# A change to a kernel

A Trainium2 kernel in raw Bass. Each change is traced through the code before it is run; then its result is given, and at the end why.

## The inputs

From the reference program:

~~~python
D_MODEL = 1024
BATCH = 1
SEQ = 1024
DEPTH = 2
DEC_BATCH = 1
DEC_SEQ = 32
PAST_LEN = 128
CHUNK = 64
N_MIXERS = 2
N_LAYERS_A = (DEPTH + 1) // 2
N_LAYERS_B = DEPTH // 2
A_HEADS = 16
A_HEAD_DIM = D_MODEL // A_HEADS
A_KV_HEADS = 4
A_GROUP = A_HEADS // A_KV_HEADS
IDX_HEADS = 8
IDX_DIM = 64
TOPK_MAX = 256
A_QBLOCK = CHUNK
A_Q_COLS = A_HEADS * A_HEAD_DIM
A_KV_COLS = A_KV_HEADS * A_HEAD_DIM
IDX_Q_COLS = IDX_HEADS * IDX_DIM
A_SPLITS = (A_Q_COLS, A_Q_COLS + A_KV_COLS, A_Q_COLS + 2 * A_KV_COLS,
            A_Q_COLS + 2 * A_KV_COLS + IDX_Q_COLS, A_Q_COLS + 2 * A_KV_COLS + IDX_Q_COLS + IDX_DIM)
A_IN_COLS = A_SPLITS[-1] + IDX_HEADS
IDX_SCALE = IDX_DIM ** -0.5 * IDX_HEADS ** -0.5
B_HEADS = 8
B_HEAD_DIM = D_MODEL // (2 * B_HEADS)
B_QBLOCK = 128
B_IN_COLS = 3 * B_HEADS * 2 * B_HEAD_DIM
D_FF = -(-8 * D_MODEL // (3 * 256)) * 256
PLE_DIM = 256
ALPHA = (2 * DEPTH) ** 0.25
BETA = (8 * DEPTH) ** -0.25
LN_EPS = 1e-5
_drawn_inputs = setup_inputs
def setup_inputs(seed: int = 0) -> dict:
    key = jax.random.key(seed)
    ks = jax.random.split(key, 24)
    n = jax.random.normal
    f32 = jnp.float32
    return {
        'x_prompt': n(ks[0], (BATCH, SEQ, D_MODEL), f32),
        'x_sample': n(ks[1], (DEC_BATCH, DEC_SEQ, D_MODEL), f32),
        'cache_a_k': n(ks[2], (N_LAYERS_A, DEC_BATCH, PAST_LEN, A_KV_HEADS, A_HEAD_DIM), f32),
        'cache_a_v': n(ks[3], (N_LAYERS_A, DEC_BATCH, PAST_LEN, A_KV_HEADS, A_HEAD_DIM), f32),
        'cache_a_kidx': n(ks[4], (N_LAYERS_A, DEC_BATCH, PAST_LEN, IDX_DIM), f32),
        'cache_b_k': n(ks[5], (N_LAYERS_B, DEC_BATCH, PAST_LEN, B_HEADS, 2 * B_HEAD_DIM), f32),
        'cache_b_v': n(ks[6], (N_LAYERS_B, DEC_BATCH, PAST_LEN, B_HEADS, 2 * B_HEAD_DIM), f32),
        'p_prompt': n(ks[7], (DEPTH, BATCH, SEQ, PLE_DIM), f32),
        'p_sample': n(ks[8], (DEPTH, DEC_BATCH, DEC_SEQ, PLE_DIM), f32),
        'a_w_in': n(ks[9], (N_LAYERS_A, D_MODEL, A_IN_COLS), f32) * D_MODEL ** -0.5,
        'a_w_out': n(ks[10], (N_LAYERS_A, A_Q_COLS, D_MODEL), f32) * (A_Q_COLS ** -0.5 * BETA),
        'b_w_in': n(ks[11], (N_LAYERS_B, D_MODEL, B_IN_COLS), f32) * D_MODEL ** -0.5,
        'b_lambda': n(ks[12], (N_LAYERS_B, 4, B_HEAD_DIM), f32) * 0.1,
        'b_subln': 1.0 + 0.02 * n(ks[13], (N_LAYERS_B, 2 * B_HEAD_DIM), f32),
        'b_w_out': n(ks[14], (N_LAYERS_B, 2 * B_HEADS * B_HEAD_DIM, D_MODEL), f32) * ((2 * B_HEADS * B_HEAD_DIM) ** -0.5 * BETA),
        'ffn_w13': n(ks[15], (DEPTH, D_MODEL, 2 * D_FF), f32) * D_MODEL ** -0.5,
        'ffn_w2': n(ks[16], (DEPTH, D_FF, D_MODEL), f32) * (D_FF ** -0.5 * BETA),
        'ple_w_proj': n(ks[17], (DEPTH, PLE_DIM, D_MODEL), f32) * (PLE_DIM ** -0.5 * BETA),
        'ple_w_gate': n(ks[18], (DEPTH, D_MODEL, D_MODEL), f32) * D_MODEL ** -0.5,
        'ln_gain': 1.0 + 0.02 * n(ks[19], (DEPTH, 2, D_MODEL), f32),
        'ln_bias': 0.02 * n(ks[20], (DEPTH, 2, D_MODEL), f32),
    }
def setup_inputs(seed=0):
    import zlib
    import numpy as np
    out = dict(_drawn_inputs(seed))
    spreads = {}
    factors = {}
    for name, (base, spread) in spreads.items():
        noise = np.random.default_rng([zlib.crc32(name.encode()), seed]).standard_normal(out[name].shape)
        drawn = base * np.exp(spread * noise) if base else spread * noise
        out[name] = __import__('jax').numpy.asarray(drawn.astype(out[name].dtype))
    for name, factor in factors.items():
        out[name] = (out[name] * factor).astype(out[name].dtype)
    return out
~~~

## The kernel

This version passes the check below. Parts that the changes do not touch are left out, as marked.

~~~python
import math
from contextlib import ExitStack
import concourse.bass as bass
from concourse import mybir
ALU = mybir.AluOpType
ACT = mybir.ActivationFunctionType
F32 = mybir.dt.float32
F32R = mybir.dt.float32r
P = 128
D = 1024
KC = D // P
SEQ, NEW, PAST = 1024, 32, 128
TOK = SEQ + NEW
PIECES = 3
TP = TOK // PIECES
QT = SEQ // P
SAMPLE = QT
CHUNK = 64
KV = 4
IDXH, IDXD = 8, 64
TOPK, TOPK_SAMPLE = 256, (PAST + NEW) // 4
BH = 8
DFF = 2816
PLE = 256
DEPTH = 2
LIMIT = 99
ALPHA = (2 * DEPTH) ** 0.25
EPS = 1e-5
BIG = 1.0e30
BARRED = -3.0e38
TAKEN = -3.3e38
TAKEN_BELOW = -3.2e38
# ... lines 33 to 39 left out
VNEW, VCACHE = QT, QT + 1
# ... lines 41 to 54 left out
    for name, passes, slots in phases:
# ... lines 56 to 59 left out
PLAN = ring_plan()
def turn(phase, i, u):
    base, slots = PLAN[phase]
    s = slots[u]
    return s, i * slots.count(s) + (base[s] + slots[:u].count(s))
def load_unit(c, sp, phase, i, u, parts, kc):
    s, n = turn(phase, i, u)
    sp.wait_ge(c.split[s], 2 * n + 2)
    for dst, src in parts:
        sp.dma_start(dst(c.w_raw[s][:, 0:kc]), src).then_inc(c.loaded[s], 32 // len(parts))
def whole(t):
# ... lines 71 to 87 left out
def await_piece(c, eng, phase, i, u, t, sem, before):
    if t < PIECES - 1:
        eng.wait_ge(sem, 2 * before + t + 1)
    else:
        s, n = turn(phase, i, u)
        eng.wait_ge(c.used[s], n + 2)
# ... lines 94 to 100 left out
def unit_product(c, out, s, kc, xh, xl, t, cols=P):
    return product(c, out, [((c.w_hi[s][:, k, 0:cols], c.w_lo[s][:, k, 0:cols]),
                             (xh[:, k, piece(t)], xl[:, k, piece(t)])) for k in range(kc)])
def piece(t):
    return slice(TP * t, TP * t + TP)
def bank(c, b, n=512):
    return c.psum[:, 512 * b:512 * b + n]
def load_x(c):
# ... lines 109 to 117 left out
    s_c, s_l = c.sem("const_steps"), c.sem("lambda_steps")
    x = c.dram["x_prompt"].rearrange("b (t p) d -> (b t) p d", p=P)
    def sync(sp):
# ... lines 121 to 131 left out
        sp.wait_ge(s_t, 4 + 4 * 3 + 2)
        sp.dma_start(nat[0:NEW, 0], c.dram["x_sample"].rearrange("b t d -> (b t) d")).then_inc(s_tail, 16)
    def pool(g):
# ... lines 135 to 144 stand in the diff
                       allow_small_or_imprecise_dtypes=True).then_inc(s_c, 1)
        for s in range(4):
            g.sem_inc(c.split[s], 2)
    def tensor(pe):
# ... lines 149 to 155 stand in the diff
                for b in (0, 1):
                    pe.wait_ge(s_lo, 4 * i + 2 * j + b + 1)
                    for k in range(4):
                        mm = nc.tensor.transpose(bank(c, 2 * j + b)[:, P * k:P * k + P],
                                                 nat[:, j, P * (4 * b + k):P * (4 * b + k) + P], c.ident[:, :])
                    mm.then_inc(s_t, 1)
        pe.wait_ge(s_tail, 16)
        for k in range(KC):
            mm = nc.tensor.transpose(bank(c, 4)[:, NEW * k:NEW * k + NEW], nat[0:NEW, 0, P * k:P * k + P],
                                     c.ident[0:NEW, 0:NEW])
        mm.then_inc(s_t, 1)
        pe.wait_ge(s_par, 80)
        nc.tensor.transpose(bank(c, 5)[:, 0:66], par[:, :], c.ident[0:66, 0:66]).then_inc(s_t, 1)
# ... lines 169 to 183 left out
    def vector(v):
        v.sem_inc(s_lo, 4)
        for g2 in (0, 1):
# ... lines 187 to 190 left out
        with v.Fori(0, 4) as i:
            for j in (0, 1):
                for bk, (ks, ts), b in places(i, j):
                    v.wait_ge(s_hi, 4 * i + 2 * j + b + 1)
                    nc.vector.tensor_tensor(c.x_lo[:, ks, ts], bank(c, bk).rearrange("p (k t) -> p k t", k=4),
                                            c.x_hi[:, ks, ts].bitcast(F32), ALU.subtract).then_inc(s_lo, 1)
        v.wait_ge(s_hi, 17)
        nc.vector.tensor_tensor(c.x_lo[:, :, SEQ:TOK], bank(c, 4, KC * NEW).rearrange("p (k t) -> p k t", k=KC),
                                c.x_hi[:, :, SEQ:TOK].bitcast(F32), ALU.subtract).then_inc(s_lo, 1)
        v.wait_ge(s_t, 22)
        nc.vector.tensor_copy(c.params[:, :], bank(c, 5, 66)).then_inc(s_lo, 1)
# ... lines 202 to 208 stand in the diff
        for m in (0, 1):
            nc.vector.tensor_tensor_reduce(lamp[:, :], lam[:, P * m:P * m + 64], lam[:, P * m + 64:P * m + P],
                                           1.0, 0.0, ALU.mult, ALU.add, lsum[:, m:m + 1]).then_inc(s_l, 1)
            v.wait_ge(s_l, m + 1)
        v.wait_ge(s_l, 3)
        nc.vector.tensor_tensor(c.neg_lam[:, :], lsum[:, 3:4], lsum[:, 2:3], ALU.subtract).then_inc(s_l, 1)
# ... lines 215 to 217 left out
def index_projection(c):
# ... lines 219 to 230 left out
    s_kw, s_nt, s_nat = c.sem("kiw_copied"), c.sem("kiw_transposed"), c.sem("kiw_nat_done")
# ... lines 232 to 303 left out
def selection(c):
# ... lines 305 to 311 left out
        at = P * (QT - 1 - t) if t < QT else (SEQ - P) - 32
# ... lines 313 to 325 left out
    def scalar(act):
        for n, (t, h) in enumerate(work):
            L = keys_of(t)
# ... lines 329 to 333 left out
    def vector(v):
        for t in (0, 1):
            L = keys_of(t)
# ... lines 337 to 343 left out
        for n, (t, h) in enumerate(work):
            L = keys_of(t)
# ... lines 346 to 354 left out
        for t in ranked:
            L = keys_of(t)
# ... lines 357 to 377 left out
def attention(c, kind):
    nc = c.nc
    A = kind == "A"
    name = "attn" + kind
    passes = KV if A else BH
    steps = [(g2, t) for g2 in ((0, 1) if A else (0,)) for t in range(QT + 1)]
    N = len(steps)
    no = c.phase_no
    at = c.bias_bytes if A else 0
    def place(nm, shape, dt, size=None):
        nonlocal at
        t = c.at(nm + kind, shape, dt, at)
        n = 4
        for x in shape[1:]:
            n *= x
        at += -(-n // 32) * 32
        return t
# ... lines 395 to 401 stand in the diff
    v_nat = None if A else place("v_nat", [P, 9, P], F32)
    if not A:
        dist = place("dist", [P, SEQ + PAST + NEW], F32)
# ... lines 405 to 412 stand in the diff
    s_piece, s_phi, s_plo = S("pieces"), S("pieces_hi"), S("pieces_lo")
    s_nt, s_nhi, s_nlo = S("rows_transposed"), S("rows_hi"), S("rows_done")
    s_cache, s_out = S("cache_loaded"), S("rows_stored")
    s_s, s_t, s_nb, s_exp, s_norm = S("logits"), S("logits_read"), S("row_max"), S("exp_done"), S("probs_ready")
    s_small, s_cleared = S("small_steps"), S("max_cleared")
    s_pt, s_pthi, s_ptlo = S("probs_transposed"), S("probsT_hi"), S("probsT_lo")
    s_o, s_oe = S("outputs"), S("outputs_read")
    s_dist, s_iota = S("dist_scaled"), S("dist_counted")
    per = 2 if A else 4
    def blocks(t):
        return list(range(t + 1)) if t < QT else [VCACHE, VNEW]
    def groups(t):
        b = blocks(t)
        return [b[j:j + per] for j in range(0, len(b), per)]
    first_group, g = [], 0
    for _, t in steps:
        first_group.append(g)
        g += len(groups(t))
    GROUPS = g
    wd = 64 if A else P
# ... lines 433 to 439 stand in the diff
        def weights(start, width, at):
            return w[:, :, start:][:, :, bass.ds(at, width)]
        with sp.Fori(0, passes) as i:
            head, pair = sp.snap(i * wd), sp.snap(i * 2 * P)
            if A:
                load_unit(c, sp, name, i, 0, [(lambda x: x[:, :, 0:64], weights(1024, 64, head)),
# ... lines 446 to 454 stand in the diff
            g.wait_ge(c.phase_over, 3 * no)
            nc.gpsimd.iota(dist[:, 0:SEQ], pattern=[[-1, SEQ]], base=SEQ - P, channel_multiplier=1,
                           allow_small_or_imprecise_dtypes=True).then_inc(s_iota, 1)
            nc.gpsimd.iota(dist[:, SEQ:], pattern=[[-1, PAST + NEW]], base=NEW, channel_multiplier=1,
                           allow_small_or_imprecise_dtypes=True).then_inc(s_iota, 1)
        with g.Fori(0, passes) as i:
# ... lines 461 to 469 stand in the diff
        def row_group(i, n, src, tiles, extra=None):
            b = bank(c, 4 + n % 2)
            if n >= 2:
                pe.wait_ge(s_nlo, (ROWGROUPS + 1) * i + n + 1)
            for j, t in enumerate(tiles):
                cols = P if t < QT else NEW
                mm = nc.tensor.transpose(b[0:cols, P * j:P * j + P], src[:, P * t:P * t + cols], c.ident[:, :])
            if extra is not None:
                mm = nc.tensor.transpose(b[:, P:2 * P], extra[:, :], c.ident[:, :])
            mm.then_inc(s_nt, 1)
        def logits(i, s):
            g2, t = steps[s]
            L, q = keys_of(t), first_query(t)
            parts = [(0, P, TOK), (P, NEW, SEQ)] if t == SAMPLE else [(a, min(512, L - a), a) for a in range(0, L, 512)]
            for m in (0, 1):
                if s > 0:
                    pe.wait_ge(s_t, i * 2 * N + 2 * (s - 1) + m + 1 + 1)
                rows = slice(64 * m, 64 * m + 64)
                for a, n, key in parts:
                    o = c.psum[:, 1024 * m + a:1024 * m + a + n]
# ... lines 490 to 570 stand in the diff
            nc.scalar.activation(q_hi[:, piece(t)], bank(c, unit_banks[u][t], TP), ACT.Copy,
                                 scale=c.q_scale[:, g2:g2 + 1] if A else 0.125).then_inc(s_phi, 1)
        def exps(i, s):
            g2, t = steps[s]
            L = keys_of(t)
            act.wait_ge(s_nb, i * N + s + 1)
            for m in (0, 1):
                sigma = 2.0 ** (-(2 * g2 + m + 1) / 2) if A else 1.0
# ... lines 579 to 591 stand in the diff
                                         ACT.Copy).then_inc(s_pthi, 1)
                else:
                    e = width * len(gr)
                    nc.scalar.activation(pt_hi[:, sl, 0:e], b[:, 0:e], ACT.Copy).then_inc(s_pthi, 2)
        with act.Fori(0, passes) as i:
            head = act.snap(i * wd)
            act.wait_ge(s_nlo, (ROWGROUPS + 1) * i + 1)
            if A:
                act.dma_start(kc_nat[:, 0:64], columns(c.dram["cache_a_k"], head)).then_inc(s_cache, 16)
                act.dma_start(kc_nat[:, 64:128], columns(c.dram["cache_a_v"], head)).then_inc(s_cache, 16)
# ... lines 602 to 647 stand in the diff
            else:
                outs = [(c.dram["new_b_k_prompt"], c.dram["new_b_k_sample"], k_nat, 0), (c.dram["new_b_v_prompt"], c.dram["new_b_v_sample"], v_nat, 0)]
            for big, small, rows, o in outs:
                act.dma_start(big[0, 0].rearrange("(t p) h d -> p t (h d)", p=P)[:, :, bass.ds(head, wd)],
                             rows[:, 0:QT, o:o + wd]).then_inc(s_out, 16)
# ... lines 653 to 665 stand in the diff
            v.wait_ge(s_phi, 9 * i + n + 1)
            nc.vector.scalar_tensor_tensor(out=q_lo[:, piece(t)], in0=bank(c, unit_banks[u][t], TP),
                                           scalar=c.q_scale[:, g2:g2 + 1] if A else 0.125,
                                           in1=q_hi[:, piece(t)].bitcast(F32), op0=ALU.mult,
                                           op1=ALU.subtract).then_inc(s_plo, 1)
        def read_logits(i, s):
            g2, t = steps[s]
            L, sl = keys_of(t), s % 3
            for m in (0, 1):
                v.wait_ge(s_s, i * 2 * N + 2 * s + m + 1)
# ... lines 676 to 688 left out
            nc.vector.tensor_tensor(stat[:, sl, 2:4], stat[:, sl, 0:2], neg, ALU.mult).then_inc(s_nb, 1)
        def normalise(i, s):
            g2, t = steps[s]
            L, sl = keys_of(t), s % 3
            v.wait_ge(s_exp, i * 2 * N + 2 * s + 2)
            nc.vector.reciprocal(stat[:, sl, 6:8], stat[:, sl, 4:6]).then_inc(s_small, 1)
            v.wait_ge(s_small, (i * N + s) * (1 if A else 3) + 1)
            p0, p1 = prob[:, sl, 0, 0:L], prob[:, sl, 1, 0:L]
            if A:
                nc.vector.tensor_scalar(p0, p0, stat[:, sl, 6:7], None, ALU.mult)
                nc.vector.tensor_scalar(p1, p1, stat[:, sl, 7:8], None, ALU.mult).then_inc(s_norm, 1)
            else:
                nc.vector.tensor_tensor(stat[:, sl, 7:8], stat[:, sl, 7:8], c.neg_lam[:, :], ALU.mult).then_inc(s_small, 1)
                v.wait_ge(s_small, (i * N + s) * 3 + 2)
                nc.vector.tensor_scalar(p1, p1, stat[:, sl, 7:8], None, ALU.mult).then_inc(s_small, 1)
# ... lines 704 to 716 stand in the diff
                    nc.vector.tensor_tensor(pt_lo[0:NEW, sl, width:2 * width], b[0:NEW, width:2 * width],
                                            pt_hi[0:NEW, sl, width:2 * width].bitcast(F32),
                                            ALU.subtract).then_inc(s_ptlo, 1)
                else:
# ... lines 721 to 729 stand in the diff
                    ins = nc.vector.tensor_copy(c.o_col[64 * m:64 * m + 64, bass.ds(2 * i + g2, 1), q:q + w_],
                                                c.psum[64:128, e - w_:e].rearrange("p (a t) -> p a t", a=1))
            else:
                ins = nc.vector.tensor_copy(c.o_col[:, bass.ds(i, 1), q:q + w_],
                                            c.psum[:, ob + P - w_:ob + P].rearrange("p (a t) -> p a t", a=1))
            ins.then_inc(s_oe, 1)
        v.sem_inc(s_t, 1)
        v.sem_inc(s_ptlo, 1)
        v.sem_inc(s_oe, 1)
        v.sem_inc(s_nlo, 1)
        if not A:
# ... lines 741 to 743 left out
            v.wait_ge(s_dist, 1)
            nc.vector.memset(dist[0:64, SEQ - CHUNK:SEQ], BIG).then_inc(s_dist, 1)
            v.wait_ge(s_dist, 2)
# ... lines 747 to 781 stand in the diff
                                                    k_hi[0:64, TOK:KEYCOLS].bitcast(F32), ALU.subtract)
# ... lines 783 to 809 stand in the diff
            else:
                nc.vector.tensor_scalar(dist[:, :], dist[:, :], 0.5, None, ALU.mult).then_inc(s_dist, 1)
                v.wait_ge(s_dist, i + 4)
    return sync, pool, tensor, scalar, vector
def out_projection(c, kind):
    nc = c.nc
    name = "out" + kind
    o_hi = c.at("o_hi" + kind, [P, KC, TOK], F32R, 0)
    o_lo = c.at("o_lo" + kind, [P, KC, TOK], F32R, 33792)
    sq = c.at("o_sq" + kind, [P, KC, TP], F32, 67584)
    rr = c.at("o_rr" + kind, [P, KC, TP], F32, 0)
    S = lambda n: c.sem(n + kind)
    s_hi, s_lo, s_p, s_y = S("o_hi_done"), S("o_lo_done"), S("out_pieces"), S("out_added")
    if kind == "B":
        s_sq, s_ms, s_sd, s_rs = S("o_squares"), S("o_mean_sq"), S("o_root"), S("o_scaled")
    w = (c.dram["a_w_out"] if kind == "A" else c.dram["b_w_out"])[0].rearrange("(k p) n -> p k n", p=P)
    heads8 = c.psum[:, :].rearrange("p (h n) -> p h n", h=8)[:, :, 0:TP]
    def sync(sp):
        with sp.Fori(0, 4) as i:
            for u in (0, 1):
                load_unit(c, sp, name, i, u, [(whole, w[:, :, bass.ds(2 * P * i + P * u, P)])], KC)
# ... lines 831 to 834 left out
    def tensor(pe):
        if kind == "B":
# ... lines 837 to 843 stand in the diff
                s = unit_ready(c, pe, name, i, u)
                for t in range(PIECES):
# ... lines 846 to 849 left out
    def scalar(act):
        if kind == "B":
            for t in range(PIECES):
                if t > 0:
# ... lines 854 to 860 stand in the diff
    def vector(v):
        if kind == "B":
            for t in range(PIECES):
                o = c.o_col[:, :, piece(t)]
                v.wait_ge(s_sd, t + 1)
                nc.vector.reciprocal(rr[:, :, :], rr[:, :, :]).then_inc(s_rs, 1)
                v.wait_ge(s_rs, 3 * t + 1)
                nc.vector.tensor_tensor(o, o, rr[:, :, :], ALU.mult).then_inc(s_rs, 1)
                v.wait_ge(s_rs, 3 * t + 2)
                nc.vector.tensor_scalar(o, o, c.rms_gain[:, :], None, ALU.mult).then_inc(s_rs, 1)
        for t in range(PIECES):
            v.wait_ge(s_hi, t + 1)
            nc.vector.tensor_tensor(o_lo[:, :, piece(t)], c.o_col[:, :, piece(t)], o_hi[:, :, piece(t)].bitcast(F32),
                                    ALU.subtract).then_inc(s_lo, 1)
# ... lines 875 to 889 left out
def layer_norm(c, layer, which):
    nc = c.nc
    tag = f"_{layer}{which}"
    sq = [c.at(f"ln_sq{j}{tag}", [P, KC, TP], F32, 11264 * j) for j in (0, 1)]
# ... lines 894 to 897 left out
    s_mean, s_d, s_sq, s_var, s_sd, s_r, s_full, s_hi, s_lo = c.ln_sems
# ... lines 899 to 909 left out
    def tensor(pe):
        for t in range(PIECES):
            for k in range(KC):
                mm = nc.tensor.matmul(bank(c, t, TP), c.mean_d[:, :], c.o_col[:, k, piece(t)],
# ... lines 914 to 960 left out
def ffn(c, layer):
# ... lines 962 to 967 left out
    S = lambda n: c.sem(n + tag)
    s_pn, s_pt, s_ph, s_pl = S("p_loaded"), S("p_transposed"), S("p_hi_done"), S("p_lo_done")
# ... lines 970 to 1144 left out
def store_y(c):
    nc = c.nc
    rows = c.at("y_rows", [P, 4, D], F32, 32768)
    s_t, s_c, s_s = c.sem("y_transposed"), c.sem("y_copied"), [c.sem(f"y_stored{j}") for j in range(4)]
# ... lines 1149 to 1156 left out
    def tensor(pe):
        for t in range(QT + 1):
            n = P if t < QT else NEW
            for b in (0, 1):
# ... lines 1161 to 1163 left out
                for j in range(4):
                    mm = nc.tensor.transpose(bank(c, k % 8)[0:n, P * j:P * j + P],
# ... lines 1166 to 1187 left out
def program(nc, drams):
    with ExitStack() as ctx:
# ... lines 1190 to 1192 left out
        c.sem = lambda n: ctx.enter_context(nc.semaphore(n))
        def sb(n, shape, dt=F32):
            return ctx.enter_context(nc.sbuf_tensor(n, shape, dt))
        c.x_rows = c.dram["x_prompt"].rearrange("b t d -> (b t) d")
        c.psum = ctx.enter_context(nc.psum_tensor("psum", [P, 8 * 512], F32))
        c.x_hi, c.x_lo = sb("x_hi", [P, KC, TOK], F32R), sb("x_lo", [P, KC, TOK], F32R)
        c.o_col = sb("o_col", [P, KC, TOK])
# ... lines 1200 to 1207 stand in the diff
        c.end = nc.sbuf_usable_end
        c.base = (nc.sbuf_base + 63) // 64 * 64
        arena = sb("arena", [P, (c.end - c.base) // 4 - 16])
        c.at = lambda n, shape, dt, off: nc.alloc_sbuf_tensor_at(n, shape, dt, offset=c.base + off)
        bias_cols = bias_at(QT) + PAST + NEW
# ... lines 1213 to 1217 left out
        c.bias = c.at("bias", [P, bias_cols], F32, 0)
# ... lines 1219 to 1273 left out
~~~

## The check

Each version is built for the chip and then run in the instruction-level simulator with its race detector on. The run must end, and the outputs must be finite and agree with the reference within bounds. A version can fail by a data race, a semaphore race, a deadlock, NaN or inf, wrong values, a read of memory that it has not written, or a refusal by the build. The simulator fills memory that was never written with NaN and refuses most reads of bytes that still belong to an earlier tile.

## Change 1, to the kernel above

~~~diff
--- before.py
+++ after.py
@@ -135,10 +135,9 @@
         nc.gpsimd.memset(c.zeros[:, :], 0.0).then_inc(s_c, 1)
         nc.gpsimd.memset(c.ident[:, :], 0.0).then_inc(s_c, 1)
         nc.gpsimd.memset(c.mean_d[:, :], 1.0 / D).then_inc(s_c, 1)
-        nc.gpsimd.memset(c.mean_p[:, :], 1.0 / P).then_inc(s_c, 1)
         nc.gpsimd.memset(c.eps[:, :], EPS).then_inc(s_c, 1)
         nc.gpsimd.memset(c.neg_one[:, :], -1.0).then_inc(s_c, 1)
-        g.wait_ge(s_c, 6)
+        g.wait_ge(s_c, 5)
         nc.gpsimd.affine_select(out=c.ident[:, :], in_=c.ident[:, :], compare_op=ALU.not_equal, fill=1.0,
                                 base=0, pattern=[[-1, P]], channel_multiplier=1).then_inc(s_c, 1)
         nc.gpsimd.iota(c.dist[:, :], pattern=[[-1, SEQ]], base=SEQ - P, channel_multiplier=1,
@@ -149,7 +148,7 @@
         for s in range(4):
             pe.sem_inc(c.used[s], 1)
         pe.sem_inc(s_t, 4)
-        pe.wait_ge(s_c, 7)
+        pe.wait_ge(s_c, 6)
         with pe.Fori(0, 4) as i:
             for j in (0, 1):
                 pe.wait_ge(s_nat[j], 16 * i + 16)
@@ -202,7 +201,7 @@
         v.wait_ge(s_lo, 22)
         nc.vector.tensor_scalar(c.rms_gain[:, :], c.params[:, 64:65], 1.0 - LAMBDA_INIT, None,
                                 ALU.mult).then_inc(s_lo, 1)
-        v.wait_ge(s_c, 8)
+        v.wait_ge(s_c, 7)
         nc.vector.scalar_tensor_tensor(out=c.dist[:, :], in0=c.dist[:, :], scalar=-1.0, in1=c.dist[:, :],
                                        op0=ALU.mult, op1=ALU.max).then_inc(s_lo, 1)
         v.wait_ge(s_par, 80)
@@ -395,7 +394,7 @@
     q_hi, q_lo = place("q_hi", [P, TOK], F32R), place("q_lo", [P, TOK], F32R)
     k_hi, k_lo = place("k_hi", [P, KEYCOLS], F32R), place("k_lo", [P, KEYCOLS], F32R)
     v_hi, v_lo = place("v_hi", [P, VBLK, P], F32R), place("v_lo", [P, VBLK, P], F32R)
-    slots = 2 if A else 3
+    slots = 3
     pt_hi, pt_lo = place("pt_hi", [P, slots, 512], F32R), place("pt_lo", [P, slots, 512], F32R)
     kc_nat = place("k_cache", [P, P], F32)
     vc_nat = kc_nat if A else place("v_cache", [P, P], F32)
@@ -405,8 +404,8 @@
     stat = place("stat", [P, 3, 10], F32)
     p_at = at
     prob = place("prob", [P, 3, 2, SEQ], F32)
-    k_col = c.at("k_col" + kind, [P, TOK], F32, p_at)
-    v_col = k_col if A else c.at("v_colB", [P, TOK], F32, p_at + 8192)
+    v_col = c.at("v_col" + kind, [P, TOK], F32, p_at)
+    k_col = v_col if A else c.at("k_colB", [P, TOK], F32, p_at + 8192)
     k_nat = c.at("k_nat" + kind, [P, 9, P], F32, p_at + 16384)
     assert c.base + at <= c.end, (c.base + at, c.end)
     S = lambda n: c.sem(n + kind)
@@ -433,7 +432,8 @@
     def columns(a, at):
         return a[0, 0].rearrange("s h d -> s (h d)")[:, bass.ds(at, wd)]
     LOS = 9 if A else 6
-    unit_banks = [[0, 1, 2], [3, 6, 7], [0, 1, 2]]
+    turn_banks = (4, 5, 7)
+    unit_banks = [[0, 1, 2], [3, 6, 7], [0, 1, 2 if A else 6]]
     ROWGROUPS = 3 if A else 6
     w = (c.dram["a_w_in"] if A else c.dram["b_w_in"])[0].rearrange("(k p) n -> p k n", p=P)
     def sync(sp):
@@ -446,9 +446,10 @@
                                               (lambda x: x[:, :, 64:128], weights(1280, 64, head))], KC)
                 load_unit(c, sp, name, i, 1, [(whole, weights(0, P, pair))], KC)
             else:
-                load_unit(c, sp, name, i, 0, [(whole, weights(0, P, head))], KC)
-                load_unit(c, sp, name, i, 1, [(whole, weights(D, P, head))], KC)
-            load_unit(c, sp, name, i, 2, [(whole, weights(P, P, pair) if A else weights(2 * D, P, head))], KC)
+                v_at, k_at = sp.snap(i * P + 2 * D), sp.snap(i * P + D)
+                load_unit(c, sp, name, i, 0, [(whole, weights(0, P, v_at))], KC)
+                load_unit(c, sp, name, i, 1, [(whole, weights(0, P, k_at))], KC)
+            load_unit(c, sp, name, i, 2, [(whole, weights(P, P, pair) if A else weights(0, P, (i + BH) * P - D))], KC)
         sp.wait_ge(s_out, 64 * passes)
     def pool(g):
         if not A:
@@ -461,9 +462,9 @@
             for u in range(3):
                 split_unit(c, g, name, i, u, KC)
     def tensor(pe):
-        def unit(i, u):
+        def unit(i, u, pieces=range(PIECES)):
             s = unit_ready(c, pe, name, i, u)
-            for t in range(PIECES):
+            for t in pieces:
                 o = bank(c, unit_banks[u][t], TP)
                 last = unit_product(c, o, s, KC, c.x_hi, c.x_lo, t)
                 piece_done(c, last, t, s_piece, s)
@@ -490,81 +491,78 @@
                     last = product(c, o, [((q_hi[rows, q:q + P], q_lo[rows, q:q + P]),
                                            (k_hi[rows, key:key + n], k_lo[rows, key:key + n]))])
                 last.then_inc(s_s, 1)
-        def output(i, s):
-            g2, t = steps[s]
-            gs, ob = groups(t), bank(c, 6 + s % 2)
-            pe.wait_ge(s_norm, i * N + s + 1)
-            pr = prob[:, s % 3]
-            def turn_over(j):
-                n = first_group[s] + j
-                if n >= 2:
-                    pe.wait_ge(s_ptlo, i * GROUPS + n - 2 + 1 + 1)
-                b = bank(c, 4 + n % 2)
-                for x, blk in enumerate(gs[j]):
-                    key = P * (per * j + x)
-                    w_ = NEW if blk == VNEW else P
-                    for m in range(2 if A else 1):
-                        col = P * ((2 * x + m) if A else x)
-                        mm = nc.tensor.transpose(b[0:w_, col:col + P], pr[:, m, key:key + w_], c.ident[:, :])
-                mm.then_inc(s_pt, 1)
-            def multiply(j):
-                n = first_group[s] + j
-                pe.wait_ge(s_ptlo, i * GROUPS + n + 1 + 1)
-                sl = n % slots
-                width = 2 * P if A else P
-                for x, blk in enumerate(gs[j]):
-                    r = slice(0, NEW if blk == VNEW else P)
-                    cols = slice(width * x, width * x + width)
-                    first, lastb = (j == 0 and x == 0), (j == len(gs) - 1 and x == len(gs[j]) - 1)
-                    trio = ((v_hi, pt_hi), (v_hi, pt_lo), (v_lo, pt_hi))
-                    for k, (vv, pp) in enumerate(trio):
-                        mm = nc.tensor.matmul(ob[:, 0:width], vv[r, blk, :], pp[r, sl, cols],
-                                              start=(first and k == 0), stop=(lastb and k == 2))
-                return mm
-            turn_over(0)
-            for j in range(len(gs)):
-                if j + 1 < len(gs):
-                    turn_over(j + 1)
-                if j == 0 and s >= 2:
-                    pe.wait_ge(s_oe, i * N + s - 2 + 1 + 1)
-                mm = multiply(j)
-            mm.then_inc(s_o, 1)
+        def turn_over(i, s, j):
+            t = steps[s][1]
+            n = first_group[s] + j
+            if n >= 3:
+                pe.wait_ge(s_ptlo, i * GROUPS + n - 3 + 1 + 1)
+            b = bank(c, turn_banks[n % 3])
+            for x, blk in enumerate(groups(t)[j]):
+                key = P * (per * j + x)
+                w_ = NEW if blk == VNEW else P
+                for m in range(2 if A else 1):
+                    col = P * ((2 * x + m) if A else x)
+                    mm = nc.tensor.transpose(b[0:w_, col:col + P], prob[:, s % 3, m, key:key + w_], c.ident[:, :])
+            mm.then_inc(s_pt, 1)
+        def multiply(i, s, j):
+            gs = groups(steps[s][1])
+            n = first_group[s] + j
+            pe.wait_ge(s_ptlo, i * GROUPS + n + 1 + 1)
+            sl, o = n % slots, 512 * 6
+            width = 2 * P if A else P
+            for x, blk in enumerate(gs[j]):
+                r = slice(0, NEW if blk == VNEW else P)
+                cols = slice(width * x, width * x + width)
+                first, lastb = (j == 0 and x == 0), (j == len(gs) - 1 and x == len(gs[j]) - 1)
+                trio = ((v_hi, pt_hi), (v_hi, pt_lo), (v_lo, pt_hi))
+                for k, (vv, pp) in enumerate(trio):
+                    mm = nc.tensor.matmul(c.psum[:, o:o + width], vv[r, blk, :], pp[r, sl, cols],
+                                          start=(first and k == 0), stop=(lastb and k == 2))
+            return mm
         with pe.Fori(0, passes) as i:
             pe.wait_ge(s_t, i * 2 * N + 1)
             unit(i, 0)
             pe.wait_ge(s_oe, i * N + 1)
-            unit(i, 1)
+            unit(i, 1, (0, 1))
             pe.wait_ge(s_ptlo, i * GROUPS + 1)
-            if A:
-                pe.wait_ge(s_cache, 32 * i + 32)
-                pe.wait_ge(s_phi, 9 * i + 3)
-                row_group(i, 0, k_col, range(0, 4))
-                row_group(i, 1, k_col, range(4, 8))
-                row_group(i, 2, k_col, [QT], kc_nat)
-            else:
-                pe.wait_ge(s_plo, LOS * i + 3)
-                unit(i, 2)
-                pe.wait_ge(s_cache, 32 * i + 32)
+            pe.wait_ge(s_phi, 9 * i + 3)
+            row_group(i, 0, v_col, range(0, 4))
+            row_group(i, 1, v_col, range(4, 8))
+            unit(i, 1, (2,))
+            pe.wait_ge(s_cache, 32 * i + 32)
+            row_group(i, 2, v_col, [QT], kc_nat if A else None)
+            if not A:
+                unit(i, 2, (0, 1))
                 pe.wait_ge(s_phi, 9 * i + 6)
-                row_group(i, 0, k_col, range(0, 4))
-                row_group(i, 1, k_col, range(4, 8))
-                row_group(i, 2, k_col, [QT], kc_nat)
-                pe.wait_ge(s_phi, 9 * i + 9)
-                row_group(i, 3, v_col, range(0, 4))
-                row_group(i, 4, v_col, range(4, 8))
-                row_group(i, 5, v_col, [QT])
-            pe.wait_ge(s_plo, LOS * i + 6)
-            pe.wait_ge(s_nlo, (ROWGROUPS + 1) * i + ROWGROUPS + 1 + 1)
-            for s in range(N):
+                row_group(i, 3, k_col, range(0, 4))
+                row_group(i, 4, k_col, range(4, 8))
+                pe.wait_ge(s_plo, LOS * i + 2)
+                unit(i, 2, (2,))
+                row_group(i, 5, k_col, [QT], kc_nat)
+            pe.wait_ge(s_plo, LOS * i + 5)
+            for s in range(N + 2):
+                if s == 2:
+                    pe.wait_ge(s_plo, LOS * i + 6)
+                    pe.wait_ge(s_nlo, (ROWGROUPS + 1) * i + ROWGROUPS + 1 + 1)
                 if A and s == QT + 1:
                     pe.wait_ge(s_t, i * 2 * N + 2 * s + 1)
                     unit(i, 2)
                     pe.wait_ge(s_plo, LOS * i + 9)
-                logits(i, s)
+                n = len(groups(steps[s - 2][1])) if s >= 2 else 0
                 if s >= 2:
-                    output(i, s - 2)
-            output(i, N - 2)
-            output(i, N - 1)
+                    pe.wait_ge(s_norm, i * N + s - 2 + 1)
+                for j in range(min(2, n)):
+                    turn_over(i, s - 2, j)
+                if s < N:
+                    logits(i, s)
+                if s >= 3:
+                    pe.wait_ge(s_oe, i * N + s - 3 + 1 + 1)
+                for j in range(n):
+                    if j + 2 < n:
+                        turn_over(i, s - 2, j + 2)
+                    mm = multiply(i, s - 2, j)
+                if n:
+                    mm.then_inc(s_o, 1)
     def scalar(act):
         def q_piece(i, n, t, u, g2):
             await_piece(c, act, name, i, u, t, s_piece, 3 * i + u)
@@ -579,13 +577,13 @@
                 nc.scalar.activation(prob[:, s % 3, m, 0:L], prob[:, s % 3, m, 0:L], ACT.Exp,
                                      bias=stat[:, s % 3, 2 + m:3 + m], scale=sigma,
                                      accum_out=stat[:, s % 3, 4 + m:5 + m]).then_inc(s_exp, 1)
-        def transposed(i, s):
-            g2, t = steps[s]
-            for j, gr in enumerate(groups(t)):
+        def transposed(i, s, some):
+            t = steps[s][1]
+            for j, gr in list(enumerate(groups(t)))[some]:
                 n = first_group[s] + j
                 act.wait_ge(s_pt, i * GROUPS + n + 1)
                 width = (2 * P if A else P)
-                sl, b = n % slots, bank(c, 4 + n % 2)
+                sl, b = n % slots, bank(c, turn_banks[n % 3])
                 if t == SAMPLE:
                     nc.scalar.activation(pt_hi[:, sl, 0:width], b[:, 0:width], ACT.Copy).then_inc(s_pthi, 1)
                     nc.scalar.activation(pt_hi[0:NEW, sl, width:2 * width], b[0:NEW, width:2 * width],
@@ -602,46 +600,51 @@
             else:
                 act.dma_start(kc_nat[:, :], columns(c.dram["cache_b_k"], head)).then_inc(s_cache, 16)
                 act.dma_start(vc_nat[:, :], columns(c.dram["cache_b_v"], head)).then_inc(s_cache, 16)
-            if A:
-                for t in range(PIECES):
-                    await_piece(c, act, name, i, 0, t, s_piece, 3 * i)
-                    b = unit_banks[0][t]
-                    nc.scalar.activation(k_col[:, piece(t)], bank(c, b, TP), ACT.Copy)
-                    src = c.psum[0:64, 512 * b:512 * b + TP]
-                    nc.scalar.activation(k_hi[0:64, piece(t)], src, ACT.Copy)
-                    nc.scalar.activation(k_hi[64:128, piece(t)], src, ACT.Copy).then_inc(s_phi, 1)
-                for t in range(PIECES):
-                    q_piece(i, 3 + t, t, 1, 0)
-            else:
-                for t in range(PIECES):
-                    q_piece(i, t, t, 0, 0)
-                for t in range(PIECES):
-                    await_piece(c, act, name, i, 1, t, s_piece, 3 * i + 1)
-                    nc.scalar.activation(k_col[:, piece(t)], bank(c, unit_banks[1][t], TP), ACT.Copy)
-                    nc.scalar.activation(k_hi[:, piece(t)], bank(c, unit_banks[1][t], TP), ACT.Copy).then_inc(s_phi, 1)
-                for t in range(PIECES):
-                    await_piece(c, act, name, i, 2, t, s_piece, 3 * i + 2)
-                    nc.scalar.activation(v_col[:, piece(t)], bank(c, unit_banks[2][t], TP), ACT.Copy).then_inc(s_phi, 1)
-            act.wait_ge(s_cache, 32 * i + 32)
-            act.wait_ge(s_nt, ROWGROUPS * i + 1)
-            nc.scalar.activation(v_hi[:, VCACHE, :], vc_nat[:, :], ACT.Copy).then_inc(s_nhi, 1)
-            for n in range(ROWGROUPS):
+            def rows(n):
                 b = bank(c, 4 + n % 2)
                 act.wait_ge(s_nt, ROWGROUPS * i + n + 1)
-                if n == 2:
+                if n == 0:
+                    nc.scalar.activation(v_hi[:, VCACHE, :], vc_nat[:, :], ACT.Copy).then_inc(s_nhi, 1)
+                if n == ROWGROUPS - 1:
                     if A:
                         nc.scalar.activation(k_hi[0:64, TOK:KEYCOLS], b[0:64, P:2 * P], ACT.Copy)
                         ins = nc.scalar.activation(k_hi[64:128, TOK:KEYCOLS], b[0:64, P:2 * P], ACT.Copy)
                     else:
                         ins = nc.scalar.activation(k_hi[:, TOK:KEYCOLS], b[:, P:2 * P], ACT.Copy)
-                if A or n >= 3:
-                    r = n % 3
-                    if r < 2:
-                        ins = nc.scalar.activation(v_hi[:, 4 * r:4 * r + 4, :], b.rearrange("p (t d) -> p t d", t=4), ACT.Copy)
-                    else:
-                        ins = nc.scalar.activation(v_hi[0:NEW, VNEW, :], b[0:NEW, 0:P], ACT.Copy)
-                if A or n >= 2:
+                if n < 2:
+                    ins = nc.scalar.activation(v_hi[:, 4 * n:4 * n + 4, :], b.rearrange("p (t d) -> p t d", t=4), ACT.Copy)
+                elif n == 2:
+                    ins = nc.scalar.activation(v_hi[0:NEW, VNEW, :], b[0:NEW, 0:P], ACT.Copy)
+                if n < 3 or n == ROWGROUPS - 1:
                     ins.then_inc(s_nhi, 1)
+            def k_piece(t):
+                await_piece(c, act, name, i, 1, t, s_piece, 3 * i + 1)
+                nc.scalar.activation(k_col[:, piece(t)], bank(c, unit_banks[1][t], TP), ACT.Copy)
+                nc.scalar.activation(k_hi[:, piece(t)], bank(c, unit_banks[1][t], TP), ACT.Copy).then_inc(s_phi, 1)
+            for t in range(PIECES):
+                await_piece(c, act, name, i, 0, t, s_piece, 3 * i)
+                b = unit_banks[0][t]
+                ins = nc.scalar.activation(v_col[:, piece(t)], bank(c, b, TP), ACT.Copy)
+                if A:
+                    src = c.psum[0:64, 512 * b:512 * b + TP]
+                    nc.scalar.activation(k_hi[0:64, piece(t)], src, ACT.Copy)
+                    ins = nc.scalar.activation(k_hi[64:128, piece(t)], src, ACT.Copy)
+                ins.then_inc(s_phi, 1)
+            second = (lambda t: q_piece(i, 3 + t, t, 1, 0)) if A else k_piece
+            second(0)
+            second(1)
+            act.wait_ge(s_cache, 32 * i + 32)
+            rows(0)
+            rows(1)
+            second(2)
+            rows(2)
+            if not A:
+                q_piece(i, 6, 0, 2, 0)
+                q_piece(i, 7, 1, 2, 0)
+                rows(3)
+                rows(4)
+                q_piece(i, 8, 2, 2, 0)
+                rows(5)
             act.wait_ge(s_nlo, (ROWGROUPS + 1) * i + ROWGROUPS + 2)
             if A:
                 outs = [(c.dram["new_a_k_prompt"], c.dram["new_a_k_sample"], k_nat, 0), (c.dram["new_a_v_prompt"], c.dram["new_a_v_sample"], k_nat, 64)]
@@ -653,13 +656,15 @@
                 act.dma_start(columns(small, head),
                              rows[0:NEW, QT, o:o + wd]).then_inc(s_out, 16)
             for s in range(N + 2):
-                if 1 <= s <= N:
-                    exps(i, s - 1)
                 if A and s == QT + 1:
                     for t in range(PIECES):
                         q_piece(i, 6 + t, t, 2, 1)
                 if s >= 2:
-                    transposed(i, s - 2)
+                    transposed(i, s - 2, slice(0, 2))
+                if 1 <= s <= N:
+                    exps(i, s - 1)
+                if s >= 2:
+                    transposed(i, s - 2, slice(2, None))
     HI_ROWS = 4 if A else 5
     def vector(v):
         def q_piece(i, n, t, u, g2):
@@ -704,13 +709,13 @@
                 v.wait_ge(s_small, (i * N + s) * 3 + 3)
                 nc.vector.scalar_tensor_tensor(out=p0, in0=p0, scalar=stat[:, sl, 6:7], in1=p1, op0=ALU.mult,
                                                op1=ALU.add).then_inc(s_norm, 1)
-        def transposed(i, s):
-            g2, t = steps[s]
-            for j, gr in enumerate(groups(t)):
+        def transposed(i, s, some):
+            t = steps[s][1]
+            for j, gr in list(enumerate(groups(t)))[some]:
                 n = first_group[s] + j
                 v.wait_ge(s_pthi, 2 * (i * GROUPS + n + 1))
                 width = (2 * P if A else P)
-                sl, b = n % slots, bank(c, 4 + n % 2)
+                sl, b = n % slots, bank(c, turn_banks[n % 3])
                 if t == SAMPLE:
                     nc.vector.tensor_tensor(pt_lo[:, sl, 0:width], b[:, 0:width],
                                             pt_hi[:, sl, 0:width].bitcast(F32), ALU.subtract)
@@ -721,9 +726,11 @@
                     e = width * len(gr)
                     nc.vector.tensor_tensor(pt_lo[:, sl, 0:e], b[:, 0:e], pt_hi[:, sl, 0:e].bitcast(F32),
                                             ALU.subtract).then_inc(s_ptlo, 1)
+        def take_output(i, s):
+            g2, t = steps[s]
             v.wait_ge(s_o, i * N + s + 1)
             q, w_ = (P * t, P) if t < QT else (SEQ, NEW)
-            ob = 512 * (6 + s % 2)
+            ob = 512 * 6
             if A:
                 for m in (0, 1):
                     e = ob + P * m + P
@@ -747,35 +754,19 @@
             nc.vector.tensor_scalar(dist[:, :], dist[:, :], 0.5, None, ALU.mult).then_inc(s_dist, 1)
             v.wait_ge(s_dist, 3)
         with v.Fori(0, passes) as i:
-            if A:
-                for t in range(PIECES):
-                    v.wait_ge(s_phi, 9 * i + t + 1)
-                    b = unit_banks[0][t]
-                    src = c.psum[0:64, 512 * b:512 * b + TP]
-                    nc.vector.tensor_tensor(k_lo[0:64, piece(t)], src, k_hi[0:64, piece(t)].bitcast(F32), ALU.subtract)
-                    nc.vector.tensor_tensor(k_lo[64:128, piece(t)], src, k_hi[0:64, piece(t)].bitcast(F32),
-                                            ALU.subtract).then_inc(s_plo, 1)
-                for t in range(PIECES):
-                    q_piece(i, 3 + t, t, 1, 0)
-            else:
-                for t in range(PIECES):
-                    q_piece(i, t, t, 0, 0)
-                for t in range(PIECES):
-                    v.wait_ge(s_phi, 9 * i + 3 + t + 1)
-                    nc.vector.tensor_tensor(k_lo[:, piece(t)], bank(c, unit_banks[1][t], TP),
-                                            k_hi[:, piece(t)].bitcast(F32), ALU.subtract).then_inc(s_plo, 1)
-            v.wait_ge(s_nhi, HI_ROWS * i + 1)
-            nc.vector.tensor_tensor(v_lo[:, VCACHE, :], vc_nat[:, :], v_hi[:, VCACHE, :].bitcast(F32),
-                                    ALU.subtract).then_inc(s_nlo, 1)
-            for n in range(ROWGROUPS):
+            def rows_of(n):
                 b = bank(c, 4 + n % 2)
+                if n == 0:
+                    v.wait_ge(s_nhi, HI_ROWS * i + 1)
+                    nc.vector.tensor_tensor(v_lo[:, VCACHE, :], vc_nat[:, :], v_hi[:, VCACHE, :].bitcast(F32),
+                                            ALU.subtract).then_inc(s_nlo, 1)
                 r = n % 3
-                rows = k_nat if A or n < 3 else v_nat
-                if A or n >= 2:
-                    v.wait_ge(s_nhi, HI_ROWS * i + (n + 2 if A else n))
+                rows = k_nat if A or n >= 3 else v_nat
+                if n < 3 or n == ROWGROUPS - 1:
+                    v.wait_ge(s_nhi, HI_ROWS * i + (n + 2 if n < 3 else 5))
                 else:
                     v.wait_ge(s_nt, ROWGROUPS * i + n + 1)
-                if n == 2:
+                if n == ROWGROUPS - 1:
                     if A:
                         for m in (0, 1):
                             nc.vector.tensor_tensor(k_lo[64 * m:64 * m + 64, TOK:KEYCOLS], b[0:64, P:2 * P],
@@ -783,27 +774,61 @@
                     else:
                         nc.vector.tensor_tensor(k_lo[:, TOK:KEYCOLS], b[:, P:2 * P],
                                                 k_hi[:, TOK:KEYCOLS].bitcast(F32), ALU.subtract)
-                if A or n >= 3:
-                    if r < 2:
-                        nc.vector.tensor_tensor(v_lo[:, 4 * r:4 * r + 4, :], b.rearrange("p (t d) -> p t d", t=4),
-                                                v_hi[:, 4 * r:4 * r + 4, :].bitcast(F32), ALU.subtract)
-                    else:
-                        nc.vector.tensor_tensor(v_lo[0:NEW, VNEW, :], b[0:NEW, 0:P],
-                                                v_hi[0:NEW, VNEW, :].bitcast(F32), ALU.subtract)
+                if n < 2:
+                    nc.vector.tensor_tensor(v_lo[:, 4 * r:4 * r + 4, :], b.rearrange("p (t d) -> p t d", t=4),
+                                            v_hi[:, 4 * r:4 * r + 4, :].bitcast(F32), ALU.subtract)
+                elif n == 2:
+                    nc.vector.tensor_tensor(v_lo[0:NEW, VNEW, :], b[0:NEW, 0:P],
+                                            v_hi[0:NEW, VNEW, :].bitcast(F32), ALU.subtract)
                 if r < 2:
                     nc.vector.tensor_copy(rows[:, 4 * r:4 * r + 4, :], b.rearrange("p (t d) -> p t d", t=4)).then_inc(s_nlo, 1)
                 else:
                     nc.vector.tensor_copy(rows[0:NEW, QT, :], b[0:NEW, 0:P]).then_inc(s_nlo, 1)
-            for s in range(N + 2):
+            def k_piece(t):
+                v.wait_ge(s_phi, 9 * i + (0 if A else 3) + t + 1)
+                if A:
+                    b = unit_banks[0][t]
+                    src = c.psum[0:64, 512 * b:512 * b + TP]
+                    nc.vector.tensor_tensor(k_lo[0:64, piece(t)], src, k_hi[0:64, piece(t)].bitcast(F32), ALU.subtract)
+                    ins = nc.vector.tensor_tensor(k_lo[64:128, piece(t)], src, k_hi[0:64, piece(t)].bitcast(F32),
+                                                  ALU.subtract)
+                else:
+                    ins = nc.vector.tensor_tensor(k_lo[:, piece(t)], bank(c, unit_banks[1][t], TP),
+                                                  k_hi[:, piece(t)].bitcast(F32), ALU.subtract)
+                ins.then_inc(s_plo, 1)
+            if A:
+                for t in range(PIECES):
+                    k_piece(t)
+            second = (lambda t: q_piece(i, 3 + t, t, 1, 0)) if A else k_piece
+            second(0)
+            second(1)
+            rows_of(0)
+            rows_of(1)
+            second(2)
+            rows_of(2)
+            if not A:
+                q_piece(i, 6, 0, 2, 0)
+                q_piece(i, 7, 1, 2, 0)
+                rows_of(3)
+                rows_of(4)
+                q_piece(i, 8, 2, 2, 0)
+                rows_of(5)
+            for s in range(N + 3):
                 if A and s == QT + 1:
                     for t in range(PIECES):
                         q_piece(i, 6 + t, t, 2, 1)
+                if s >= 3:
+                    take_output(i, s - 3)
+                if 2 <= s < N + 2:
+                    transposed(i, s - 2, slice(0, 2))
                 if s < N:
                     read_logits(i, s)
-                if s >= 2:
-                    transposed(i, s - 2)
+                if 2 <= s < N + 2:
+                    transposed(i, s - 2, slice(2, 3))
                 if 1 <= s <= N:
                     normalise(i, s - 1)
+                if 2 <= s < N + 2:
+                    transposed(i, s - 2, slice(3, None))
             if A:
                 nc.vector.tensor_scalar(c.bias[:, :], c.bias[:, :], 0.25, None, ALU.mult).then_inc(s_dist, 1)
                 v.wait_ge(s_dist, i + 1)
@@ -837,7 +862,7 @@
             for t in range(PIECES):
                 pe.wait_ge(s_sq, t + 1)
                 for h in range(BH):
-                    mm = nc.tensor.matmul(bank(c, h, TP), c.mean_p[:, :], sq[:, h, :], start=True, stop=True)
+                    mm = nc.tensor.matmul(bank(c, h, TP), c.mean_d[:, :], sq[:, h, :], start=True, stop=True)
                 mm.then_inc(s_ms, 1)
         with pe.Fori(0, 4) as i:
             for u in (0, 1):
@@ -854,7 +879,8 @@
                     act.wait_ge(s_rs, 3 * t)
                 nc.scalar.activation(sq[:, :, :], c.o_col[:, :, piece(t)], ACT.Square).then_inc(s_sq, 1)
                 act.wait_ge(s_ms, t + 1)
-                nc.scalar.activation(rr[:, :, :], heads8, ACT.Sqrt, bias=c.eps[:, :]).then_inc(s_sd, 1)
+                nc.scalar.activation(rr[:, :, :], heads8, ACT.Sqrt, bias=c.eps[:, :],
+                                     scale=float(D // P)).then_inc(s_sd, 1)
             act.wait_ge(s_rs, 9)
         for t in range(PIECES):
             nc.scalar.activation(o_hi[:, :, piece(t)], c.o_col[:, :, piece(t)], ACT.Copy).then_inc(s_hi, 1)
@@ -1200,8 +1226,8 @@
         c.w_raw = [sb(f"w_raw{s}", [P, KC, P]) for s in (0, 1)]
         c.w_hi = [sb(f"w_hi{s}", [P, KC, P], F32R) for s in (0, 1)]
         c.w_lo = [sb(f"w_lo{s}", [P, KC, P], F32R) for s in (0, 1)]
-        c.zeros, c.ident = sb("zeros", [P, P]), sb("ident", [P, P])
-        c.mean_d, c.mean_p = sb("mean_d", [P, P]), sb("mean_p", [P, P])
+        c.zeros, c.ident = sb("zeros", [P, 1]), sb("ident", [P, P])
+        c.mean_d = sb("mean_d", [P, P])
         c.q_scale, c.neg_sigma, c.neg_one = sb("q_scale", [P, 2]), sb("neg_sigma", [P, 2, 2]), sb("neg_one", [P, 2])
         c.eps, c.neg_lam, c.rms_gain = sb("eps", [P, 1]), sb("neg_lam", [P, 1]), sb("rms_gain", [P, 1])
         c.params, c.idx_w = sb("params", [P, 66]), sb("idx_w", [P, 9, 8])
~~~

### Trace

1. The diff, in order:
- load_x: drops the `mean_p` memset; waits on `s_c` go 6→5, 7→6, 8→7.
- attention buffers: `slots` is 3 in both kinds; `v_col` at `p_at`, `k_col` of B at `p_at + 8192`.
- Banks: `turn_banks = (4, 5, 7)`; B's unit 2 uses 0, 1, 6; output stays in bank 6 only.
- sync: B loads v, k, q as units 0, 1, 2.
- tensor: units run in pieces; `turn_over`/`multiply` are split around `logits`.
- scalar and vector: row groups interleave with pieces; `transposed` is sliced; `take_output` moves one step later.
- out_projection B: `mean_d` with `scale=float(D // P)`.
- program: `zeros` becomes [P, 1]; `mean_p` goes.

2. Constants. Memsets: zeros, ident, mean_d, eps, neg_one = 5; affine_select makes 6, iota 7. All three waits match. Mean of squares: sum/1024 times 8 is sum/128, and EPS enters as bias after the scale, so the result is unchanged. Other uses of `c.zeros` are left out; no verdict rests on them.

3. Space in A grows by 2 × 2048 = 4096 bytes. In `place`: q 8448, k 2 × 1184 × 4 = 9472, v 10240, pt 12288, cache 512, stat 128, prob 24576; total 65664, taking VBLK as 10 and KEYCOLS as TOK + 128, as the uses suggest. The bias size depends on `bias_at`, left out. If it packs 36 blocks of 128 plus 160 columns, it is 19072 bytes, giving 84736. Fixed tensors: 101376 + 24576 + about 1824 = 127776; the Trainium skill gives about 208 KiB usable, 212992, leaving about 85216. Tight, about 480 bytes, and it would fit only because `zeros` and `mean_p` gave back about 1 KiB. B comes to about 75520. No overflow is shown, though the margin is not certain.

4. Weights in B. i = 7: v_at = 896 + 2048 = 2944, ending at 3072, the last column. k_at = 1920. Unit 2 uses (7 + 8)·128 − 1024 = 896, which is q. In range, and `q_piece(i, 6.., t, 2, 0)` reads unit 2.

5. Piece counters. B's `s_phi`: v 1–3, k 4–6, q 7–9; vector waits 9i+4..6 for k and n+1 = 7, 8, 9 for q. `s_plo`: k 1–3, q 4–6. A: k/v 1–3, q 4–6, second q 7–9 in both. Calling `unit` twice for unit 1 repeats `unit_ready`, whose lines are left out, while piece 2 alone reaches the `used` path that `await_piece` shows.

6. Are the unit banks free? Bank 3 and banks 0–2 follow `s_t` at i·2N+1 (all logits read). Bank 6 follows `s_oe` at i·N+1. Bank 7, now also a turn bank, is written by `unit(i, 1, (2,))` after `s_ptlo` at i·GROUPS+1. B's unit 2 pieces 0, 1 overwrite v pieces already read (`s_phi` 9i+3). Its piece 2 overwrites k piece 1 in bank 6: `pe.wait_ge(s_plo, LOS * i + 2)` means vector has subtracted k piece 1, itself after the ScalarE copy. Closed.

7. Row groups. `s_nlo` starts at 1; per pass VCACHE, then one for each row. Group 2 waits 3 = initial + VCACHE + row 0, so bank 4 is free. Group 3 waits 4 (row 1), group 5 waits 6 (row 3). `s_nhi` in B: VCACHE, rows 0, 1, 2, row 5 = 5 = HI_ROWS; A: 4. Vector waits 2, 3, 4, and 5 for B's row 5. Rows 3 and 4 have no ScalarE bank read, so waiting on `s_nt` alone creates no collision. Row 5 needs rows_of(3), which needs q pieces 0, 1, issued before; no cycle.

8. Does prob overwrite v_col, k_col or k_nat? Slots are 8192 bytes: v_col in slot 0, B's k_col in slot 1, k_nat in slot 2. `read_logits(i, 0)` follows every `rows_of`, which waits until the transposes out of v_col and k_col finished. In the next pass ScalarE writes v_col after its own `transposed` waits covered every probability transpose. k_nat's store against slot 2 rests on a wait in lines 676–688, left out. v_nat and k_nat only trade order, and the stores still share `s_out`.

9. Early logits. Steps 0 and 1 start at `s_plo` ≥ 5: all k plus q pieces 0, 1, in both kinds. Queries 0–255 lie in piece 0 (352 columns). Output banks are 0 and 2, both read: A's k pieces are in plo 1–3, B's q piece 0 in plo 4, v piece 2 in phi 3. At s = 2 plo 6 and the full `s_nlo` are awaited, before bank 6 is multiplied into, bank 7 is transposed into, or v_lo is read. Closed.

10. Ring of three. `turn_over` at n waits i·GROUPS + n − 1, which with the initial 1 means group n−3 was subtracted, freeing bank n%3. Could ScalarE refill pt slot n%3 before `multiply` of n−3? PE order is turn 0, 1, logits, then turn j+2 before multiply j. Before turn 3 multiply 0 is issued; at a new step's turn 0 all old multiplies are. The skill's TensorE page has matmuls start and complete in program order, so `s_pt` covers the multiply. GROUPS is 42 or 13; at the pass boundary all groups are awaited, so 13 % 3 ≠ 0 does no harm.

11. One output bank. Iteration s multiplies step s−2 after `s_oe` = i·N + s − 1, so outputs 0..s−3 are read. At s = 2 bank 6 was cleared by step 9's waits. Last trip, s = N+1: output N−2 is read, then N−1 written; vector's s = N+2 takes it.

12. Deadlock, t with four A groups. PE iteration s: turn 0, 1 need norm(s−2) from vector iteration s−1; logits(s) needs read_logits(s−1), same place; `s_oe` of s−3 is the first act of vector iteration s, whose `s_o` came in PE iteration s−1. ScalarE copies groups 0, 1 before exps(s−1); vector subtracts them before read_logits(s). Turn 2 needs the previous step's last group; turn 3 needs group 0, already subtracted. Vector's group 2 waits ScalarE, past exps(s−1), whose row_max came in vector iteration s−1. normalise(s−1) needs that same exps. No cycle.

13. A at s = 9: PE awaits 2·9+1 on `s_t` before unit 2 in banks 0–2; both other engines do q pieces at the top of iteration 9, having nothing pending that needs PE iteration 9. prob slot reuse: read_logits(s) overwrites step s−3, whose transposes vector consumed in iteration s−1. ScalarE's name `rows` is rebound only after its last call.

14. Weighing: orderings and counts close. The riskiest new access is the multiply into the single bank 6, and `pe.wait_ge(s_oe, i * N + s - 3 + 1 + 1)` closes it. Remaining doubt is the narrow arena and unseen uses of `zeros`; the forecast is a pass.

Verdict before the run: it passes the check (chance of passing: 83 in 100).

### Result

The version passed the check.

## Why change 1 passed

A near version failed with a data race:

~~~text
PsumBankConflict: PSUM bank conflict (core 0): Activation READ(psum) and the earlier PE WRITE(psum) both use PSUM bank 2, partitions 0-31, and nothing orders them: the earlier instruction is PE instruction #10230 and engine Activation is only synchronized with PE instructions through #10222.
Prior Instruction I-4238 :  PE Matmult out=[dt.float32@psum_set+1024:[[4096, 128], [1, 128]]] in=[dt.float32r@k_hiB_103_set+75776:[[1184, 64], [1, 128]], dt.float32r@q_loB_102_set+67584:[[1056, 64], [1, 128]]] start_tensor_calc=False stop_tensor_calc=True tile_size=(64, 128) tile_position=(64, 0)  update:S[logitsB]++1
[cut]
~~~

From that version to this one:

~~~diff
--- before.py
+++ after.py
@@ -24,5 +24,5 @@
 PLE = 256
 DEPTH = 2
-LIMIT = 9
+LIMIT = 99
 ALPHA = (2 * DEPTH) ** 0.25
 EPS = 1e-5
@@ -434,5 +434,5 @@
     LOS = 9 if A else 6
     turn_banks = (4, 5, 7)
-    unit_banks = [[0, 1, 2], [3, 6, 7], [0, 1, 2]]
+    unit_banks = [[0, 1, 2], [3, 6, 7], [0, 1, 2 if A else 6]]
     ROWGROUPS = 3 if A else 6
     w = (c.dram["a_w_in"] if A else c.dram["b_w_in"])[0].rearrange("(k p) n -> p k n", p=P)
@@ -447,7 +447,8 @@
                 load_unit(c, sp, name, i, 1, [(whole, weights(0, P, pair))], KC)
             else:
-                load_unit(c, sp, name, i, 0, [(whole, weights(2 * D, P, head))], KC)
-                load_unit(c, sp, name, i, 1, [(whole, weights(D, P, head))], KC)
-            load_unit(c, sp, name, i, 2, [(whole, weights(P, P, pair) if A else weights(0, P, head))], KC)
+                v_at, k_at = sp.snap(i * P + 2 * D), sp.snap(i * P + D)
+                load_unit(c, sp, name, i, 0, [(whole, weights(0, P, v_at))], KC)
+                load_unit(c, sp, name, i, 1, [(whole, weights(0, P, k_at))], KC)
+            load_unit(c, sp, name, i, 2, [(whole, weights(P, P, pair) if A else weights(0, P, (i + BH) * P - D))], KC)
         sp.wait_ge(s_out, 64 * passes)
     def pool(g):
@@ -536,4 +537,5 @@
                 row_group(i, 3, k_col, range(0, 4))
                 row_group(i, 4, k_col, range(4, 8))
+                pe.wait_ge(s_plo, LOS * i + 2)
                 unit(i, 2, (2,))
                 row_group(i, 5, k_col, [QT], kc_nat)
~~~

The easiest place to break is B's early logits. The tensor queue starts step 0 after `pe.wait_ge(s_plo, LOS * i + 5)`. In B that counts three k pieces and q pieces 0 and 1, so q piece 2 may still be unread. Step 0 writes the m = 0 logits at `1024 * m` in bank 0 and the m = 1 logits in bank 2.

In the near version B's unit 2 used `[0, 1, 2]`, which put q piece 2 in bank 2. Its message names a `logitsB` matmul at `psum_set+1024`, which is bank 2, with `tile_position=(64, 0)` (m = 1) and 128 keys (step 0). The Activation reader is not printed; likely it is ScalarE's `q_piece(i, 8, 2, 2, 0)`.

The line that prevents this is `[0, 1, 2 if A else 6]`. Bank 2 then last held v piece 2, whose ScalarE read `pe.wait_ge(s_phi, 9 * i + 3)` covers. Bank 6 held k piece 1, so the added `pe.wait_ge(s_plo, LOS * i + 2)` waits for vector's subtraction, which itself follows ScalarE's copy. At s = 2 the wait on `LOS * i + 6` covers q piece 2 before any output enters bank 6.

The deciding rule is that two engines may not touch one bank and quadrant unordered. The message states it, and the PSUM skill page agrees.

On a chip. No chip run of this version is shown, and a pass in the simulator leaves that open.

The trace in hindsight. Steps 6 and 9 decided it: q piece 2 lands in bank 6 behind the k piece 1 wait, and banks 0 and 2 are already read when logits begin early. Step 14 instead named the multiply into bank 6 as riskiest; the near version broke at the early logits.

Step 12 is false in one trip: "`s_oe` of s−3 is the first act of vector iteration s". In A at s = 9 three `q_piece` calls precede `take_output`. Step 13 covers that trip, and no cycle results.

The pass settles the narrow arena in step 3 and the uses of `zeros` in step 2. Step 3 guessed `bias_at`, and step 8 left the `k_nat` store to unprinted lines; step 5 rested on the left-out `unit_ready`.

To carry over. When matmuls are allowed to start before the last projection piece has been read, list which PSUM bank that piece occupies and check that no matmul released early writes it, and that the piece's new bank was drained by both of its readers.
